# Hybrid RWKV and mLSTM block with grouped top-two mixture of experts

A Trainium2 kernel in Tile, and a series of changes to it. Each change is traced through the code, then its result is given.

The first part streams mixer weights from HBM while TensorE multiplies into PSUM banks and ScalarE and VectorE evacuate them; a router then gives each of 256 tokens two experts inside one of four groups. The printed loop takes experts 0 to 30 in an order that rotates over the groups: `up_part` projects 32 gathered tokens, further blocks in `xgo` run when the count exceeds 32 and 64, and `glu`, `down` and one-hot matmuls add the weighted result to `acc`. Gate and up weights are loaded from the SP queue into SBUF slots tracked by `gu_free`, `gu_at` and `gu_place`, and down weights follow `ring`. After the loop `norm_all` normalizes and stores every row, and `rows_out` stores the last expert's rows over them by indirect DMA. Runtime counts guard blocks through `tc.If`, and the framework derives the semaphores between engines from what each instruction reads and writes.

## The inputs

The reference program's inputs, by name, type and shape:

~~~text
x: float32 [1, 256, 2048]
p: float32 [1, 1, 256, 256]
w_in: float32 [1, 2048, 10544]
mu_shift: float32 [1, 3360]
w0: float32 [1, 1024]
w_w2: float32 [1, 64, 1024]
a0: float32 [1, 1024]
w_a2: float32 [1, 64, 1024]
w_g2: float32 [1, 160, 1024]
k_k: float32 [1, 1024]
k_a: float32 [1, 1024]
r_k: float32 [1, 16, 64]
lnx_w: float32 [1, 1024]
lnx_b: float32 [1, 1024]
conv_w: float32 [1, 4, 1024]
conv_b: float32 [1, 1024]
i_bias: float32 [1, 8]
f_bias: float32 [1, 8]
mh_w: float32 [1, 1024]
b_gate: float32 [1, 4096]
w_br: float32 [1, 1024, 2048]
w_bm: float32 [1, 1024, 2048]
w_out: float32 [1, 2048, 2048]
ln1_w: float32 [1, 2048]
ln1_b: float32 [1, 2048]
w_rg: float32 [1, 2048, 4]
b_rg: float32 [1, 4]
w_re: float32 [1, 2048, 32]
b_re: float32 [1, 32]
w_gate: float32 [1, 32, 2048, 512]
w_up: float32 [1, 32, 2048, 512]
w_down: float32 [1, 32, 512, 2048]
w_pg: float32 [1, 2048, 2048]
w_ple: float32 [1, 256, 2048]
ln2_w: float32 [1, 2048]
ln2_b: float32 [1, 2048]
~~~

## The kernel

This version passes the check below. Parts that the changes do not touch are left out, as marked.

~~~python
import math
from contextlib import ExitStack, nullcontext
import numpy as np
import concourse.bass as bass
import concourse.tile as tile
from concourse import mybir
from concourse._compat import with_exitstack
FT = mybir.dt.float32
FR = mybir.dt.float32r
I32 = mybir.dt.int32
AF = mybir.ActivationFunctionType
OP = mybir.AluOpType
AX = mybir.AxisListType
ENG = mybir.EngineType
D = 2048
T = 256
NE = 32
ALPHA = 2.0 ** 0.25
CDEC = math.exp(-0.5)
_VEC = {}
_n = 0
for _name, _w in (("mu_r", 8), ("mu_k", 8), ("mu_v", 8), ("mu_l", 3), ("w0", 8), ("a0", 8), ("k_k", 8),
# ... lines 23 to 26 left out
NVEC = _n
_CST = {}
_n = 0
for _name, _w in (("ident", 128), ("tris", 128), ("tri", 128), ("blk", 128), ("ones", 128),
                  ("io32", 32), ("eye32", 32), ("eye64", 64), ("nm1", 64), ("nm1t", 64), ("lv", 320),
                  ("row4", 2), ("tile", 1)):
    _CST[_name] = _n
    _n += _w
NCST = _n
def _constants():
# ... lines 37 to 39 left out
    def put(name, a):
        c[:, _CST[name]:_CST[name] + a.shape[1]] = a
    put("ident", p == j)
    put("tri", p <= j)
    put("tris", p < j)
# ... lines 45 to 47 left out
    k = np.arange(64)[None, :]
    put("eye64", i == k)
    put("nm1", -1.0 * ((i % 2 == 1) & (k == i - 1)))
    put("nm1t", -1.0 * ((k % 2 == 1) & (i == k - 1)))
    put("lv", np.concatenate([((i // b) % 2 == 1) & (k // b == i // b - 1) for b in (2, 4, 8, 16, 32)], 1))
    put("eye32", p % 32 == np.arange(32)[None, :])
    put("io32", np.broadcast_to(np.arange(32) - 1.0e4, (128, 32)))
    put("row4", 4 * (p + 128 * np.arange(2)[None, :]) - 4096)
    put("tile", p // 32 + 4096)
    return c
def _selectors():
    s = np.zeros((8, 8, 128), np.float32)
    for h in range(8):
        s[h, h, :] = 1.0
    return s.reshape(8, 1024)
PG_AT = (-1, 8, 10, 12, 14, 16, 18, 20, 22, 24)
NPG = 206
AHEAD = 4
SKIP_TO = 24
PLE_K = (6, 8, 8, 8)
LN2_POOL = (0, 2, 4, 6)
LAST_N = 2
HOOK_GU, HOOK_LN, HOOK_IT = (-10, -5, 1, 7), 12, 17
Y_M1, Y_TG = (0, 1), (0, 1)
Y_PRO = (1, 1, 1, 2, 1, 1, 2, 2, 1, 1, 1, 1, 1, 2, 1, 2)
def _carve(t, off, *dims, p0=0, p1=128):
    n = int(np.prod(dims))
    ap = t[p0:p1, off:off + n]
    if len(dims) > 1:
        names = "abcde"[:len(dims)]
        ap = ap.rearrange("p (%s) -> p %s" % (" ".join(names), " ".join(names)),
                          **{m: d for m, d in zip(names, dims)})
    return ap
@with_exitstack
def hybrid_block(ctx: ExitStack, tc: tile.TileContext, xt, xp, vec, cst, sel8, rows, ln1c, pt, w_lora, w_rkv, w_qk,
                 w_mv, w_o, w_gt, lw, lg1, w_br, w_bm, w_out, ifb, w_rt, b_rt, w_gate, w_up, w_down, w_pg, out,
                 dbg=None):
    nc = tc.nc
    pe, act, dve, pool, sp = nc.tensor, nc.scalar, nc.vector, nc.gpsimd, nc.sync
    mm = pe.matmul
    sb = ctx.enter_context(tc.tile_pool(name="sb", bufs=1))
    ps = ctx.enter_context(tc.tile_pool(name="ps", bufs=1, space=bass.MemoryType.PSUM))
    ctx.enter_context(tc.manual_schedule())
    def dump(name, ap):
        if dbg is not None and name in dbg:
            sp.dma_start(dbg[name], ap)
    def bank2():
        return ps.tile([128, 2, 512], FT, name="dps", tag="d", bufs=2)
    def bank():
        return ps.tile([128, 512], FT, name="mps", tag="m", bufs=4)
    def big(i, dt=FT):
        return sb.tile([128, 4096], dt, name=f"B{i}", tag=f"B{i}")
    B = [big(i, FR if i in (2, 7, 8, 9) else FT) for i in range(12)]
    M = sb.tile([128, 1024], FT, name="M")
    C = sb.tile([128, NCST], FT, name="C")
    V = sb.tile([128, NVEC], FT, name="V")
    V1 = sb.tile([128, 35], FT, name="V1")
    sm = sb.tile([128, 160], FT, name="sm")
    def passing(dt=FT):
        return sb.tile([128, 1280], dt, name="R", tag="R")
    R0 = passing()
    def cst_(name, w=None, o=0):
        return C[:, _CST[name] + o:_CST[name] + o + (w or 128)]
    def v_(name, i):
        return V[:, _VEC[name] + i:_VEC[name] + i + 1]
    ident = cst_("ident")
    bdmask = cst_("tris", 256).bitcast(I32)
    xh = _carve(B[8], 0, 16, 256)
    xl = _carve(B[9], 0, 16, 256)
# ... lines 117 to 119 left out
    xraw = _carve(B[3], 0, 16, 256)
    eps_r = sm[:, 0:1]
    eps_m = sm[:, 1:2]
    eps_l = sm[:, 2:3]
# ... lines 124 to 136 left out
    def unit(kind, srcs, nk, ncol, mv, evac):
        u = len(units)
        units.append((kind, nk, ncol, mv, evac))
        for k in range(0, nk, 2):
            loads.append([s[:, k:k + 2, :] for s in srcs])
            subs.extend([(u, k, len(loads) - 1), (u, k + 1, len(loads) - 1)])
# ... lines 143 to 166 left out
    def empty(n=1, every=False):
        while n and evacs:
            try:
                next(evacs[0])
                n -= 1
            except StopIteration:
                evacs.pop(0)
        assert n or not evacs or not every
# ... lines 175 to 190 left out
    def drain():
        empty(100, True)
        while mixers:
            try:
                next(mixers[0])
            except StopIteration:
                mixers.pop(0)
# ... lines 198 to 245 left out
    Q = _carve(F1, 1548, 2, 256)
    Kp = _carve(F1, 2060, 2, 256)
    PR = _carve(K1, 0, 2, 2, 2, 128)
# ... lines 249 to 252 left out
    QK = _carve(K1, 3072, 2, 256)
# ... lines 254 to 257 left out
    BA = _carve(K2, 0, 2, 4, 4, 128)
    TG = _carve(K0, 0, 2, 4, 2, 64)
# ... lines 260 to 267 left out
    free = {"zr": -1, "zv": -1, "Q": -1, "o": -1, "y": -1}
    def shift_mix(dst, src, mu, omu):
        act.activation(dst, src, AF.Identity, bias=0.0, scale=omu)
        dve.scalar_tensor_tensor(dst[:, 1:], src[:, :255], mu, dst[:, 1:], op0=OP.mult, op1=OP.add)
    def chunk_of(p_, c):
        return p_[:, c // 2, (c % 2) * 256:(c % 2) * 256 + 256]
    def vm(name, i):
        return v_(name, i), V1[:, _VEC[name] + i:_VEC[name] + i + 1]
# ... lines 276 to 299 left out
    def evac_v(g):
        def f(p_):
            while free["zv"] < g - 1:
                yield
            for c in range(4):
                shift_mix(zv[:, c // 2, c % 2], chunk_of(p_, c), *vm("mu_v", 2 * g + c))
                yield
            if g == 0:
                mixers.append(rwkv(0))
        return f
    def pairs(out_, lhsT, rhs):
        for i in range(2):
            r = slice(64 * i, 64 * i + 64)
            mm(out_[r], lhsT[r], rhs[r], start=True, stop=True)
# ... lines 314 to 604 left out
    def evac_o(w):
        def f(p_):
            for b in range(2):
                act.activation(so[:, 4 * w + 2 * b:4 * w + 2 * b + 2].rearrange("p c t -> p (c t)"), p_[:, b],
                               AF.Sigmoid)
                yield
            free["o"] = w
        return f
# ... lines 613 to 668 left out
        def scores_late(h):
            c, n = h // 2, slice(64 * (h % 2), 64 * (h % 2) + 64)
            held[h].append(bank())
            mm(held[h][1][:, :128], kT[n, c, 128:], qT[n, c, 128:], start=True, stop=True)
        def finish(h):
            e = ew[h % 2]
            p0, p1 = held[h]
            ed = e.rearrange("p (a b) -> p a b", b=128)
            dve.tensor_tensor(ed[:, ::2, :], ed[:, ::2, :], cst_("tri")[:, None, :].to_broadcast([128, 2, 128]),
                              op=OP.mult)
            dve.tensor_tensor(e[:, :256], e[:, :256], p0[:, :256], op=OP.mult)
            dve.tensor_tensor(e[:, 256:], e[:, 256:], p1[:, :128], op=OP.mult)
# ... lines 681 to 691 left out
        def copy_out(h):
            pn2 = held.pop(h)[1][:, 128:386].rearrange("p (s n) -> p s n", s=2)
            for tb in range(2):
                act.activation(hN[:, tb, h, :], pn2[:, tb, :128], AF.Copy, scale=den[:, tb:tb + 1])
        def spread(h):
            for tb in range(2):
                dve.bn_stats(hst, hN[:, tb, h, :])
                dve.bn_aggr(hmv[:, tb, h], hst)
# ... lines 700 to 745 left out
    def evac_gate(u):
        def f(p_):
            for c in range(4):
                i = 4 * u + c
                act.activation(gates[i // 16][:, i % 16], chunk_of(p_, c), AF.Sigmoid, bias=v_("b_gate", i))
                yield
        return f
    fl = lambda a: a.rearrange("p c t -> p (c t)")
    ym, mix, xa = [], [], []
    def evac_br(u):
        def f(p_):
            for b in range(2):
                gt = fl(gates[0][:, 4 * u + 2 * b:4 * u + 2 * b + 2])
                dve.tensor_tensor(gt, gt, p_[:, b], op=OP.mult)
                yield
        return f
    def evac_bm(u):
        def f(p_):
            if u == 0:
                mix.extend(_carve(big(i, FR), 0, 16, 256) for i in (4, 5))
            for b in range(2):
# ... lines 767 to 772 left out
                hi = fl(mix[0][:, i:i + 2])
                act.activation(hi, gr, AF.Copy)
                dve.tensor_tensor(fl(mix[1][:, i:i + 2]), gr, hi.bitcast(FT), op=OP.subtract)
                yield
        return f
    stats = _carve(sm, 16, 2, 4, 6)
    def evac_out(u):
        def f(p_):
            x1, xres = xa
            for tb in range(2):
                o = slice(512 * u, 512 * u + 512)
                dve.scalar_tensor_tensor(x1[:, tb, o], xres[:, tb, o], ALPHA, p_[:, tb], op0=OP.mult,
                                         op1=OP.add)
                dve.bn_stats(stats[:, tb, u], x1[:, tb, o])
                yield
        return f
    wg_ = [None] * 12
    def place(i):
        if wg_[i] is None:
            wg_[i] = big(i)
        return wg_[i]
    def expert(e):
        return 8 * (e % 4) + e // 4
    QS = (2, 1, 0, 3)
    gus = [(e, q) for e in range(NE) for q in QS]
    gu_free = [0, 1, 2, 3]
    gu_at, gu_place = {}, {}
    def load_gu(n=8, x=None):
        while n and gu_free and len(gu_at) < len(gus):
            n -= 1
            e, q = gus[len(gu_at)]
            gu_place[e, q] = gu_free.pop(0)
            w = gu_at[e, q] = place(gu_place[e, q])
            for j, src in enumerate((w_gate, w_up)):
                if x is None:
                    s = src[expert(e)].rearrange("(p k) f -> p (k f)", k=16)
                else:
                    s = src[bass.ds(x, 1)].rearrange("e (p k) f -> p (e k f)", k=16)
                sp.dma_start(w[:, j * 2048:j * 2048 + 2048], s[:, q * 2048:q * 2048 + 2048])
    ring = []
    for e in range(NE):
        ring += [("pg", PG_AT.index(e - 1), 0)] if e - 1 in PG_AT else []
        ring += [("dn", e, 0), ("dn", e, 1)]
    loaded, last_place = [0], []
    def item(*key):
        if key == ("dn", NE - 1, 1):
            return place(last_place[0])
        return place((10, 5, 6, 7)[ring.index(key) % 4])
    def load_items(n, used=lambda e: nullcontext()):
        for kind, e, q in ring[loaded[0]:loaded[0] + n]:
            w = item(kind, e, q)
            if kind == "dn":
              with used(e):
                  s = w_down[expert(e)].rearrange("(c p) n -> p c n", p=128)
                  w = w.rearrange("p (c n) -> p c n", c=2)
                  for c in range(2) if e == NE - 1 else (slice(0, 2),):
                      sp.dma_start(w[:, c], s[:, 2 * q:2 * q + 2][:, c])
            else:
                sp.dma_start(w[:, :18 * NPG], w_pg[e])
        loaded[0] += n
    lnr = _carve(B[11], 0, 2, 2048)
    lnc = _carve(sm, 128, 2, 16)
    def load_lnr():
        sp.dma_start(sm[:, 128:160], ln1c)
        for i in range(2):
            sp.dma_start(lnr[:, i], rows[i:i + 1, :].to_broadcast([128, 2048]))
    xm = (xh, xl)
    def u_rk(g):
        unit("T", [w_rkv[0, g], w_rkv[1, g]], 16, 512, xm, evac_rk(g))
    def u_v(g):
        unit("T", [w_rkv[2, g], w_rkv[2, g + 1]], 16, 512, xm, evac_v(g))
    def u_gt(*us):
        for u in us:
            unit("T", [w_gt[u]], 16, 512, xm, evac_gate(u))
# ... lines 847 to 887 left out
    def vec_ready():
        pool.memset(Gf.rearrange("p a b c -> p (a b c)"), 0.0)
        dve.tensor_scalar(V1[:, :27], V[:, :27], -1.0, 1.0, op0=OP.mult, op1=OP.add)
        dve.tensor_scalar(V1[:, 27:], V[:, _VEC["k_a"]:_VEC["k_a"] + 8], -1.0, 1.0, op0=OP.mult, op1=OP.add)
    def part_x(q):
        s = slice(4 * q, 4 * q + 4)
        act.activation(xh[:, s], xraw[:, s], AF.Copy)
        dve.tensor_tensor(xl[:, s], xraw[:, s], xh[:, s].bitcast(FT), op=OP.subtract)
# ... lines 896 to 933 left out
    def logits(k):
        j = k % 4
        for i in range(2):
            mm(plt[32 * j:32 * j + 32, 256 * i:256 * i + 256], wrt[:, k, 4 * i:4 * i + 32], x1T[:, k, :],
               start=k < 4 and i == 0, stop=k >= 12 and i == 1)
# ... lines 939 to 973 left out
    def ple(u, pp=None):
        n = min(NPG, D - NPG * u)
        o = slice(NPG * u, NPG * u + n)
        w, wp = (_carve(item("pg", u, 0), *a) for a in ((0, 16, NPG), (16 * NPG, 2, NPG)))
        halves = lambda b: b.rearrange("p (s n) -> p s n", s=2)[:, :, :n]
        pd = bank2() if u else None
        pp = halves(pd[:, 0] if u else pp)
        k0 = 0
        for k1 in PLE_K * (u == 0) + (16,):
            for k in range(k0, k1):
                for tb in range(2):
                    mm(pp[:, tb], x1T[:, k, tb * 128:tb * 128 + 128], w[:, k, :n], start=k == 0 and tb == 0,
                       stop=k == 15 and tb == 1)
            k0 = k1
            if k1 < 16:
                yield
        pq = halves(pd[:, 1] if u else bank())
        for tb in range(2):
            for k in range(2):
                mm(pq[:, tb], ptT[:, k, tb * 128:tb * 128 + 128], wp[:, k, :n], start=k == 0 and tb == 0,
                   stop=k == 1 and tb == 1)
        load_items(1, used)
        sg = _carve(passing(), 0, 2, NPG)[:, :, :n]
        act.activation(sg, pp, AF.Sigmoid)
        dve.tensor_tensor(sg, sg, pq, op=OP.mult)
        dve.tensor_tensor(acc[:, :, o], acc[:, :, o], sg, op=OP.add)
# ... lines 1000 to 1004 left out
    def rt(*dims):
        n = int(np.prod(dims))
        a = _carve(M, ro[0], *dims)
        ro[0] += n
        return a
    lgt = _carve(M, 0, 2, 36)
    dve.tensor_tensor(lgt, plg[:, :72].rearrange("p (s n) -> p s n", s=2),
                      brt[:, None, :].to_broadcast([128, 2, 36]), op=OP.add)
    def first_max(src, n, top, sel_):
        tmp = rt(2, n)
        t1 = rt(2, 1)
        dve.tensor_reduce(top, src, axis=AX.X, op=OP.max)
        dve.tensor_tensor(tmp, src, top.to_broadcast([128, 2, n]), op=OP.is_equal)
        dve.tensor_tensor(tmp, tmp, cst_("io32", n)[:, None, :].to_broadcast([128, 2, n]), op=OP.mult)
        dve.tensor_reduce(t1, tmp, axis=AX.X, op=OP.min)
        dve.tensor_tensor(sel_, tmp, t1.to_broadcast([128, 2, n]), op=OP.is_equal)
    gmx, gsel = rt(2, 1), rt(2, 4)
    first_max(lgt[:, :, :4], 4, gmx, gsel)
    wide = lambda a: a[:, :, :, None].to_broadcast([128, 2, 4, 8])
    tall = lambda a: a[:, :, None, :].to_broadcast([128, 2, 4, 8])
    lp, le = _carve(M, 72, 2, 4, 8), rt(2, 8)
    dve.tensor_tensor(lp, lgt[:, :, 4:].rearrange("p s (g e) -> p s g e", g=4), wide(gsel), op=OP.mult)
    dve.tensor_reduce(le, lp.rearrange("p s g e -> p s e g"), axis=AX.X, op=OP.add)
    m1, s1, m2, s2 = rt(2, 1), rt(2, 8), rt(2, 1), rt(2, 8)
    first_max(le, 8, m1, s1)
# ... lines 1030 to 1032 left out
    dve.tensor_tensor(sel12, s1, s2, op=OP.add)
    msel = _carve(sm, 64, 2, 4, 8)
    wts, rnk = (sb.tile([128, 2, 4, 8], FT, name=n) for n in ("wts", "rnk"))
    dve.tensor_tensor(msel, tall(sel12), wide(gsel), op=OP.mult)
    prk = bank()
    fe = lambda a, tb: a[:, tb].rearrange("p g e -> p (g e)")
    mm(prk[:, :32], cst_("tris"), fe(msel, 0), start=True, stop=True)
    mm(prk[:, 32:64], cst_("ones"), fe(msel, 0), start=True, stop=False)
    mm(prk[:, 32:64], cst_("tris"), fe(msel, 1), start=False, stop=True)
    mm(prk[:, 64:96], cst_("ones"), fe(msel, 0), start=True, stop=False)
    mm(prk[:, 64:96], cst_("ones"), fe(msel, 1), start=False, stop=True)
    next(ple0)
    eg, gw = rt(2, 4), rt(2, 1)
    dve.tensor_tensor(eg, lgt[:, :, :4], gmx.to_broadcast([128, 2, 4]), op=OP.subtract)
    act.activation(eg, eg, AF.Exp)
    ee, w1, w2 = rt(2, 1), rt(2, 1), rt(2, 1)
    dve.tensor_tensor(ee, m2, m1, op=OP.subtract)
    act.activation(ee, ee, AF.Exp)
    dve.scalar_tensor_tensor(rnk.rearrange("p s g e -> p (s g e)"), msel.rearrange("p s g e -> p (s g e)"), -1.0e4,
                             prk[:, :64], op0=OP.mult, op1=OP.add)
    cnt = sb.tile([1, 32], I32, name="cnt")
    dve.tensor_copy(cnt, prk[0:1, 64:96])
    nxt = V[0:1, 128:160].bitcast(I32)
    def plan():
        z, a, f, x = (V[0:1, 32 * i:32 * i + 32] for i in range(4))
        order = lambda t: t.rearrange("p (a b) -> p b a", a=4)
        plain = lambda t: t.rearrange("p (b a) -> p b a", a=4)
        dve.tensor_scalar(plain(z), order(cnt), 0.0, None, op0=OP.is_equal)
        dve.tensor_scalar(plain(x), order(cst_("io32", 32)[0:1]), 10001.0, None, op0=OP.add)
        dve.memset(a, 0.0)
        n = slice(1, SKIP_TO)
        dve.memset(z[:, 1:2], 0.0)
        dve.tensor_tensor(a[:, n], z[:, 2:SKIP_TO + 1], z[:, n], op=OP.is_gt)
        dve.tensor_tensor(a[:, n], a[:, n], z[:, 3:SKIP_TO + 2], op=OP.is_gt)
        dve.tensor_tensor(f[:, 1:31], z[:, 2:32], a[:, 0:30], op=OP.max)
        dve.tensor_scalar(f[:, 1:31], f[:, 1:31], -1.0, 1.0, op0=OP.mult, op1=OP.add)
        dve.tensor_tensor(f[:, 1:31], f[:, 1:31], x[:, 2:32], op=OP.mult)
        dve.tensor_tensor(a[:, 1:30], a[:, 1:30], x[:, 3:32], op=OP.mult)
        dve.tensor_tensor(nxt[:, 1:31], f[:, 1:31], a[:, 1:31], op=OP.add)
    def expert_weights():
        dve.tensor_reduce(gw, eg, axis=AX.X, op=OP.add)
        dve.reciprocal(gw, gw)
        dve.tensor_scalar(w1, ee, 1.0, None, op0=OP.add)
        dve.reciprocal(w1, w1)
        dve.tensor_tensor(w1, w1, gw, op=OP.mult)
        dve.tensor_tensor(w2, w1, ee, op=OP.mult)
        dve.tensor_tensor(s1, s1, w1.to_broadcast([128, 2, 8]), op=OP.mult)
        dve.tensor_tensor(s2, s2, w2.to_broadcast([128, 2, 8]), op=OP.mult)
        dve.tensor_tensor(wt12, s1, s2, op=OP.add)
        dve.tensor_tensor(wts, tall(wt12), wide(gsel), op=OP.mult)
    xg = _carve(B[11], 0, 16, 128)
    yq = _carve(B[11], 2048, 2048)
    OH = _carve(M, 0, 2, 128)
    hb = _carve(M, 768, 128)
    OHo = _carve(M, 896, 2, 32)
    OHn = _carve(M, 960, 2, 32)
    rsh = sm[:, 12:14]
    wsl, wsl2 = sm[:, 14:15], V1[:, 17:18]
    xgo = [_carve(C, _CST[n], 16, 32) for n in ("eye64", "tris")]
    hbo = [_carve(sm, 32, 128), _carve(V, 0, 128)]
    def gather(oh, dst, n):
        for k0 in range(0, 16, 4):
            pf = bank().rearrange("p (k s) -> p k s", k=4)[:, :, :n]
            for k in range(4):
                kc = k0 + k
                for tb in range(2):
                    mm(pf[:, k, :], x1[:, tb, kc * 128:kc * 128 + 128], oh[:, tb, :], start=tb == 0, stop=tb == 1)
            act.activation(dst[:, k0:k0 + 4, :], pf, AF.Copy)
    def hot_quad(e0):
        dve.tensor_tensor(OH.rearrange("p s (e n) -> p s e n", e=4),
                          rnk[:, :, :, e0 // 4, None].to_broadcast([128, 2, 4, 32]),
                          cst_("io32", 32)[:, None, None, :].to_broadcast([128, 2, 4, 32]), op=OP.is_equal)
    def gather_quad(e0, lo=0):
        gather(OH[:, :, lo:], xg[:, :, lo:], 128 - lo)
        dve.tensor_tensor(OH.rearrange("p s (e n) -> p s e n", e=4), OH.rearrange("p s (e n) -> p s e n", e=4),
                          wts[:, :, :, e0 // 4, None].to_broadcast([128, 2, 4, 32]), op=OP.mult)
    def up_part(e, q, xs, pu):
        w = _carve(gu_at[e, q], 0, 2, 4, 512)
        for k in range(4):
            for j in range(4):
                mm(pu[32 * j:32 * j + 32].rearrange("p (a f) -> p a f", a=2), xs[:, 4 * q + k, :],
                   w[:, :, k, 128 * j:128 * j + 128], start=q == QS[0] and k == 0,
                   stop=q == QS[-1] and k == 3)
    def glu(pu, dst):
        act.activation(dst, pu[:, :128], AF.Sigmoid)
        dve.tensor_tensor(dst, dst, pu[:, :128], op=OP.mult)
        dve.tensor_tensor(dst, dst, pu[:, 128:256], op=OP.mult)
    def turn_h(h):
        ph = bank()
        pe.transpose(ph[:, :128], h, ident)
        act.activation(h, ph[:, :128], AF.Copy)
        return h
    def down(e, hT_, pd=None, cs=range(4)):
        pd = bank() if pd is None else pd
        for c in cs:
            w = _carve(item("dn", e, c // 2), 0, 2, 2048)
            for j in range(4):
                mm(pd[32 * j:32 * j + 32, :], hT_[:, 32 * c:32 * c + 32], w[:, c % 2, 512 * j:512 * j + 512],
                   start=c == 0, stop=c == 3)
        return pd
    def weights(sw, swt):
        pw = bank()
        for tb in range(2):
            pe.transpose(pw[:, tb * 128:tb * 128 + 128], sw[:, tb, :], ident)
        act.activation(swt, pw[:, :256], AF.Copy)
        return pw
    def scatter():
        SWT = _carve(passing(), 0, 256)
        weights(OH, SWT)
        yield
        for j in range(4):
            pt_, o = bank2(), slice(512 * j, 512 * j + 512)
            for tb in range(2):
                mm(pt_[:, tb, :], SWT[:, tb * 128:tb * 128 + 128], yq[:, o], start=True, stop=True)
            dve.tensor_tensor(acc[:, :, o], acc[:, :, o], pt_, op=OP.add)
    def hot(dst, e, base, n):
        dve.tensor_scalar(rsh, rnk[:, :, e % 4, e // 4], float(-base), None, op0=OP.add)
        for tb in range(2):
            dve.tensor_scalar(dst[:, tb, :].rearrange("p (j n) -> p j n", j=n),
                              cst_("io32", 32)[:, None, :].to_broadcast([128, n, 32]), rsh[:, tb:tb + 1], None,
                              op0=OP.is_equal)
    def pick(oh, src=None, yo=None):
        src = x1 if src is None else src
        yo = _carve(passing(), 0, 512) if yo is None else yo
        pz = bank()
        for tb in range(2):
            for j in range(4):
                mm(pz[32 * j:32 * j + 32, :], oh[:, tb, :], src[:, tb, 512 * j:512 * j + 512], start=tb == 0,
                   stop=tb == 1)
        act.activation(yo, pz, AF.Copy)
        return yo
    def turn(yo, dst):
        pz = bank()
        for i in range(4):
            pe.transpose(pz[:, 128 * i:128 * i + 128], yo[:, 128 * i:128 * i + 128], ident)
        act.activation(dst.rearrange("p (j i) s -> p i j s", i=4),
                       pz.rearrange("p (i j s) -> p i j s", i=4, s=32), AF.Copy)
    def gather_over(e, base, dst):
        hot(OHo, e, base, 1)
        turn(pick(OHo), dst)
    def hot_over(e, base, r, at=512):
        oh = _carve(r, at, 2, 128)
        hot(oh, e, base, 4)
        return oh.bitcast(FT)
    def turn_over(e, oh, ws, pw=None):
        pw = bank() if pw is None else pw
        for tb in range(2):
            pe.transpose(pw[:, tb * 128:tb * 128 + 128], oh[:, tb], ident)
        for tb in range(2):
            mm(pw[:, 256:257], oh[:, tb], wts[:, tb, e % 4, e // 4:e // 4 + 1], start=tb == 0, stop=tb == 1)
        dve.tensor_copy(ws, pw[:, 256:257])
        return pw
    def put_over(pw, r):
        act.activation(_carve(r, 1024, 256), pw[:, :256], AF.Copy)
    def weights_over(e, base, r):
        put_over(turn_over(e, hot_over(e, base, r), wsl), r)
    def scatter_over(pd, r, zs, ws=wsl):
        yh, yl, oht = _carve(r, 0, 512), _carve(r, 512, 512), _carve(r, 1024, 256)
        act.activation(yh, pd, AF.Copy, scale=ws)
        dve.scalar_tensor_tensor(yl, pd, ws, yh.bitcast(FT), op0=OP.mult, op1=OP.subtract)
        for tb in range(2):
            pz = [bank() if z is None else z for z in zs[4 * tb:4 * tb + 4]]
            for y in (yh, yl):
                for j, z in enumerate(pz):
                    q = slice(32 * j, 32 * j + 32)
                    mm(z, oht[q, tb * 128:tb * 128 + 128], y[q], start=y is yh, stop=y is yl)
            for j, z in enumerate(pz):
                o = slice(512 * j, 512 * j + 512)
                dve.tensor_tensor(acc[:, tb, o], acc[:, tb, o], z, op=OP.add)
    def block_over(e, base, h):
        r = passing(FR)
        pd = down(e, turn_h(h))
        weights_over(e, base, r)
        scatter_over(pd, r, [None] * 8)
    def rest(e, c0, base):
        if base < T:
            with tc.If(c0 > base):
                gather_over(e, base, xgo[0])
                pu = bank()
                for q in QS:
                    up_part(e, q, xgo[0], pu[:, :256])
                glu(pu, hbo[0])
                block_over(e, base, hbo[0])
                rest(e, c0, base + 32)
    def count(e, **kw):
        return nc.values_load(cnt[0:1, expert(e):expert(e) + 1], min_val=0, max_val=256,
                              skip_runtime_bounds_check_because="a count of 256 tokens", **kw)
    def used(e):
        return tc.If(count(e, engines=(ENG.SP,)) > 0)
    lr = _carve(yq, 0, 512)
    lj = _carve(yq, 512, 2, 512)
    same = _carve(yq, 1536, 128)
    oh_l = _carve(yq, 1664, 2, 128)
    ar = _carve(M, 256, 512)
    wrow, idx = V1[:, 3:4], V1[:, 4:5].bitcast(I32)
    mvj, dj, sj, mrow, rrow, stj = V1[:, 5:7], V1[:, 7:8], V1[:, 8:9], V1[:, 9:10], V1[:, 10:11], V1[:, 11:17]
    def last_ready():
        pool.memset(lr, 0.0)
        for j in range(4):
            sp.dma_start(lr[32 * j:32 * j + 2], rows[2:4, 512 * j:512 * j + 512])
        dve.tensor_copy(same.rearrange("p (j n) -> p j n", j=4),
                        cst_("eye32", 32)[:, None, :].to_broadcast([128, 4, 32]))
    def spread_rows(ln2):
        r = passing(FR)
        rh, rl, sel = _carve(r, 0, 512), _carve(r, 512, 512), _carve(r, 1024, 2, 128)
        act.activation(rh, lr, AF.Copy)
        dve.tensor_tensor(rl, lr, rh.bitcast(FT), op=OP.subtract)
        dve.tensor_copy(sel, cst_("eye32", 2)[:, :, None].to_broadcast([128, 2, 128]))
        yield
        for j in range(4):
            n = slice(32 * j, 32 * j + 2)
            for i in range(2):
                pz = bank()
                mm(pz, sel[n, i, :], rh[n], start=True, stop=False)
                mm(pz, sel[n, i, :], rl[n], start=False, stop=True)
                act.activation(ln2[:, i, 512 * j:512 * j + 512], pz, AF.Copy)
                dve.tensor_copy(lj[32 * j:32 * j + 32, i], pz[32 * j:32 * j + 32])
            yield
    def norm_all(ln2, ob):
        for tb in range(2):
            for u in range(4):
                dve.bn_stats(stats[:, tb, u], acc[:, tb, 512 * u:512 * u + 512])
            dve.bn_aggr(mv[:, tb], stats[:, tb])
            act.activation(mv[:, tb, 1:2], mv[:, tb, 1:2], AF.Sqrt, bias=eps_l)
        for tb in range(2):
            dve.reciprocal(mv[:, tb, 1:2], mv[:, tb, 1:2])
        yield
        for tb in range(2):
            for u in range(4):
                o = slice(512 * u, 512 * u + 512)
                a, z = acc[:, tb, o], ob[:, tb, o]
                dve.scalar_tensor_tensor(z, a, mv[:, tb, 0:1], ln2[:, 0, o], op0=OP.subtract, op1=OP.mult)
                if 4 * tb + u in LN2_POOL:
                    act.activation(z, z, AF.Copy, scale=mv[:, tb, 1:2])
                    pool.tensor_tensor(z, z, ln2[:, 1, o], op=OP.add)
                else:
                    dve.scalar_tensor_tensor(z, z, mv[:, tb, 1:2], ln2[:, 1, o], op0=OP.mult, op1=OP.add)
                if u == 3:
                    sp.dma_start(out[tb * 128:tb * 128 + 128, :], ob[:, tb])
                yield
    def rows_ready(base):
        hot(oh_l, NE - 1, base, 4)
        pick(oh_l[:, :, :32], acc, ar)
        pw = bank()
        for tb in range(2):
            mm(pw[:, :1], oh_l[:, tb, :], wts[:, tb, (NE - 1) % 4, (NE - 1) // 4, None], start=tb == 0, stop=tb == 1)
        for tb in range(2):
            mm(pw[:, 1:2], oh_l[:, tb, :], cst_("row4", 1, tb), start=tb == 0, stop=tb == 1)
        dve.tensor_copy(wrow, pw[:, :1])
        dve.tensor_tensor(idx, pw[:, 1:2], cst_("tile", 1), op=OP.add)
    def rows_out(pd):
        z = _carve(passing(), 0, 512)
        dve.scalar_tensor_tensor(z, pd, wrow, ar, op0=OP.mult, op1=OP.add)
        dve.bn_stats(stj, z)
        dve.bn_aggr(mvj, stj)
        pz = bank()
        mm(pz[:, :1], same, mvj[:, :1], start=True, stop=True)
        dve.scalar_tensor_tensor(dj, pz[:, :1], -0.25, mvj[:, :1], op0=OP.mult, op1=OP.add)
        dve.scalar_tensor_tensor(sj, dj, dj, mvj[:, 1:2], op0=OP.mult, op1=OP.add)
        mm(pz[:, 1:2], same, sj, start=True, stop=True)
        dve.tensor_scalar(mrow, pz[:, :1], 0.25, None, op0=OP.mult)
        act.activation(rrow, pz[:, 1:2], AF.Sqrt, scale=0.25, bias=eps_l)
        dve.scalar_tensor_tensor(z, z, mrow, lj[:, 0], op0=OP.subtract, op1=OP.mult)
        dve.reciprocal(rrow, rrow)
        dve.scalar_tensor_tensor(z, z, rrow, lj[:, 1], op0=OP.mult, op1=OP.add)
        pool.indirect_dma_start(out=out.rearrange("t (j n) -> (t j) n", j=4),
                                out_offset=bass.IndirectOffsetOnAxis(ap=idx, axis=0), in_=z, in_offset=None,
                                bounds_check=4 * T - 1, oob_is_err=False)
    hot_quad(0)
    yo = pick(OH[:, :, :32])
    c0 = count(0)
    next(ple0)
    turn(yo, xg[:, :, :32])
    next(ple0)
    expert_weights()
    plan()
    with tc.If(c0 > 32):
        gather_over(0, 32, xgo[0])
        with tc.If(c0 > 64):
            gather_over(0, 64, xgo[1])
    for e in range(NE - 1):
        i = e % 4
        with tc.If(c0 > 96):
            rest(e, c0, 96)
            gather_over(e, 32, xgo[0])
            gather_over(e, 64, xgo[1])
        sr = iter(())
        if e < NE - 2:
            hot(OHo, e + 1, 32, 1)
            hot(OHn, e + 1, 64, 1)
        else:
            ln2 = _carve(place((10, 5, 6, 7)[(len(ring) - 1) % 4]), 0, 2, 2048)
            sr = spread_rows(ln2)
        if e:
            pu, pu2 = bank2(), bank2()
        pus = [pu[:, 0, :256], pu[:, 1, :256], pu2[:, 0, :256]]
        some = lambda: tc.If(c0 > 0) if e else nullcontext()
        for q in QS:
            with some():
                up_part(e, q, xg[:, :, 32 * i:32 * i + 32], pus[0])
                if q == QS[-1]:
                    glu(pus[0], hb)
            with tc.If(c0 > 32):
                up_part(e, q, xgo[0], pus[1])
                with tc.If(c0 > 64):
                    up_part(e, q, xgo[1], pus[2])
            gu_free.append(gu_place[e, q])
            if e == 0:
                load_gu()
            next(sr, None)
        list(sr)
        if e == 0:
            list(ple0)
            gather_quad(0, 32)
        with tc.If(c0 > 32):
            glu(pus[1], hbo[0])
            with tc.If(c0 > 64):
                glu(pus[2], hbo[1])
        if e:
            v = nc.values_load(nxt[0:1, e:e + 1], min_val=0, max_val=NE, engines=(ENG.SP,),
                               skip_runtime_bounds_check_because="an expert, or 0")
            with tc.If(v > 0):
                load_gu(4, nc.s_assert_within(v - 1, 0, NE - 1, skip_runtime_bounds_check_because="v is positive"))
        if e == NE - 2:
            last_place.append(gu_free.pop())
            load_items(2, used)
        c1 = count(e + 1)
        if e < NE - 2:
            ry = passing()
            with tc.If(c1 > 32):
                yo = pick(OHo, None, _carve(ry, 0, 512))
                with tc.If(c1 > 64):
                    yo2 = pick(OHn, None, _carve(ry, 512, 512))
                    turn(yo2, xgo[1])
                turn(yo, xgo[0])
        pd = down(e, turn_h(hb))
        zs = [None, pu2[:, 0], None, None, None, None, pu2[:, 1], pu2[:, 0]]
        if e == NE - 2:
            pul, zs[1] = pu2[:, 0, :256], None
            up_part(e + 1, QS[0], xg[:, :, 96:], pul)
        if e >= NE - 4:
            r = passing(FR)
            weights_over(e, 0, r)
            if e == NE - 2:
                up_part(e + 1, QS[1], xg[:, :, 96:], pul)
            scatter_over(pd, r, [None] * 8)
        if e == NE - 2:
            up_part(e + 1, QS[2], xg[:, :, 96:], pul)
        for j in range(4 if e < NE - 4 else 0):
            src, dst = pd[32 * j:32 * j + 32, :], yq[32 * i:32 * i + 32, 512 * j:512 * j + 512]
            act.activation(dst, src, AF.Copy)
        r = passing(FR)
        oh = hot_over(e, 32, r)
        oh2 = hot_over(e, 64, r, 0)
        with tc.If(c0 > 32):
            turn_h(hbo[0])
            put_over(turn_over(e, oh, wsl), r)
            with tc.If(c0 > 64):
                turn_over(e, oh2, wsl2, pu[:, 1])
                down(e, turn_h(hbo[1]), pu[:, 0])
            down(e, hbo[0], pu2[:, 1])
        if e < NE - 3:
            load_items(2, used)
        with tc.If(c0 > 32):
            scatter_over(pu2[:, 1], r, zs)
            with tc.If(c0 > 64):
                put_over(pu[:, 1], r)
                scatter_over(pu[:, 0], r, [None] * 8, wsl2)
        c0 = c1
        if i == 3:
            sc = scatter()
            next(sc)
            hot_quad(e + 1)
            gather_quad(e + 1)
            list(sc)
        if e == NE - 4:
            last_ready()
            rows_ready(0)
        if e in PG_AT:
            list(ple(PG_AT.index(e)))
            if e == PG_AT[-1]:
                gu_free.append(4)
    e = NE - 1
    ob = _carve(item("dn", NE - 2, 0), 0, 2, 2048)
    na = norm_all(ln2, ob)
    next(na)
    pd = bank()
    up_part(e, QS[3], xg[:, :, 96:], pul)
    for _ in range(LAST_N):
        next(na)
    glu(pul, hb)
    hT = turn_h(hb)
    act.activation(sm[:, 15:16], one_c, AF.Sqrt)
    list(na)
    down(e, hT, pd)
    rows_out(pd)
    def rest_last(base):
        if base < T:
            with tc.If(c0 > base):
                gather_over(e, base, xgo[0])
                pu = bank()
                for q in QS:
                    up_part(e, q, xgo[0], pu[:, :256])
                glu(pu, hbo[0])
                rows_ready(base)
                rows_out(down(e, turn_h(hbo[0])))
                rest_last(base + 32)
    rest_last(32)
def _layout(i):
    f = lambda n: np.asarray(i[n])[0]
    A = np.ascontiguousarray
    perm = (16 * np.arange(128)[None, :] + np.arange(16)[:, None]).reshape(-1)
    kp = lambda w, n: A(w.reshape(n, 128, w.shape[1]).transpose(1, 0, 2))
    tiles = lambda w, c: A(np.stack([kp(w[:, o:o + c], w.shape[0] // 128) for o in range(0, w.shape[1], c)]))
    x, p, w_in = np.asarray(i["x"])[0], f("p"), f("w_in")
    a = {}
    a["xt"] = kp(x.T, 16)
    a["xp"] = A(x[:, perm])
    cols = {"mu_l": np.zeros(384, np.float32)}
    mu = f("mu_shift")
    cols["mu_r"], cols["mu_k"], cols["mu_v"] = mu[:1024], mu[1024:2048], mu[2048:3072]
    cols["mu_l"][:288] = mu[3072:]
    for n in ("w0", "a0", "k_k", "k_a", "lnx_w", "lnx_b", "conv_b", "mh_w", "b_gate"):
        cols[n] = f(n)
    cols["r_k"] = f("r_k").reshape(-1)
    for j in range(4):
        cols["cw%d" % j] = f("conv_w")[j]
    vec = np.zeros((128, NVEC), np.float32)
    for n, v in cols.items():
        vec[:, _VEC[n]:_VEC[n] + v.size // 128] = v.reshape(-1, 128).T
    a["vec"] = vec
    a["cst"] = _constants()
    a["sel8"] = _selectors()
    a["ln1c"] = A(np.concatenate([f("ln1_w").reshape(128, 16), f("ln1_b").reshape(128, 16)], 1))
    a["rows"] = A(np.stack([f("ln1_w")[perm], f("ln1_b")[perm], f("ln2_w"), f("ln2_b")]))
    a["pt"] = kp(p.T, 2)
    lora = np.zeros((D, 384), np.float32)
    lora[:, :288] = w_in[:, 3072:3360]
    lora[:, 288:296] = w_in[:, 5408:5416]
    lora[:, 320:328] = w_in[:, 5416:5424]
    a["w_lora"] = kp(lora, 16)
    a["w_rkv"] = A(tiles(w_in[:, :3072], 256).reshape(3, 4, 128, 16, 256))
    a["w_qk"] = tiles(w_in[:, 3360:4384], 512)
    a["w_mv"] = tiles(w_in[:, 4384:5408], 512)
    a["w_o"] = tiles(w_in[:, 5424:6448], 512)
    a["w_gt"] = tiles(w_in[:, 6448:], 512)
    low = np.concatenate([np.concatenate([f("w_w2"), f("w_a2")], 0).reshape(128, 4, 256),
                          f("w_g2")[:128].reshape(128, 4, 256)], 2)
    a["lw"] = A(low.transpose(1, 0, 2))
    a["lg1"] = A(f("w_g2")[128:].reshape(32, 4, 256).transpose(1, 0, 2))
    a["w_br"] = tiles(f("w_br"), 512)
    a["w_bm"] = tiles(f("w_bm"), 512)
    a["w_out"] = tiles(f("w_out")[:, perm], 512)
    a["ifb"] = A(np.concatenate([f("i_bias"), f("f_bias")])[None])
    a["w_rt"] = A(np.concatenate([f("w_rg"), f("w_re")], 1).reshape(128, 16, 36))
    a["b_rt"] = A(np.concatenate([f("b_rg"), f("b_re")])[None])
    for n in ("w_gate", "w_up", "w_down"):
        a[n] = A(f(n))
    n = -(-D // NPG)
    wpg, wpl = np.zeros((128, 16, n * NPG), np.float32), np.zeros((128, 2, n * NPG), np.float32)
    wpg[:, :, :D], wpl[:, :, :D] = f("w_pg").reshape(128, 16, D), kp(f("w_ple"), 2)
    cut = lambda w, m: w.reshape(128, m, n, NPG).transpose(2, 0, 1, 3).reshape(n, 128, m * NPG)
    a["w_pg"] = A(np.concatenate([cut(wpg, 16), cut(wpl, 2)], 2))
    return a
_INS = ["xt", "xp", "vec", "cst", "sel8", "rows", "ln1c", "pt", "w_lora", "w_rkv", "w_qk", "w_mv", "w_o", "w_gt", "lw",
        "lg1", "w_br", "w_bm", "w_out", "ifb", "w_rt", "b_rt", "w_gate", "w_up", "w_down", "w_pg"]
_OUTS = [((256, 2048), "float32")]
def kernel(**inputs):
# ... lines 1501 to 1508 left out
    for name in _INS:
        a = laid[name]
        arrays[f"in_{name}_dram"] = a
        args.append(nc.dram_tensor(f"in_{name}_dram", a.shape, _mybir.dt.from_np(a.dtype), kind="ExternalInput").ap())
    for i, (shape, dtype) in enumerate(_OUTS):
        dt = _mybir.dt.from_np(_np.dtype(dtype))
        args.append(nc.dram_tensor(f"out_{i}_dram", shape, dt, kind="ExternalOutput").ap())
# ... lines 1516 to 1521 left out
~~~

## The check

Each version is built for the chip and then run in the instruction-level simulator with its race detector on. The run must end, and the outputs must be finite and agree with the reference within bounds. A version can fail by a data race (a PSUM bank conflict among them), a semaphore race, a deadlock, NaN or inf, wrong values, a read of memory that it has not written, or a refusal by the build. The simulator fills memory that was never written with NaN and refuses most reads of bytes that still belong to an earlier tile. Tile gives a tile its slot at its first write; tiles of one tag take their slots in the order in which the code first writes them, while other ready work may be reordered; a deadlock over slots is found when the kernel is built.

## Change 1, to the kernel above

~~~diff
--- before.py
+++ after.py
@@ -66,7 +66,7 @@
 SKIP_TO = 24
 PLE_K = (6, 8, 8, 8)
 LN2_POOL = (0, 2, 4, 6)
-LAST_N = 2
+LAST_N = (2, 2, 2)
 HOOK_GU, HOOK_LN, HOOK_IT = (-10, -5, 1, 7), 12, 17
 Y_M1, Y_TG = (0, 1), (0, 1)
 Y_PRO = (1, 1, 1, 2, 1, 1, 2, 2, 1, 1, 1, 1, 1, 2, 1, 2)
@@ -1224,7 +1224,7 @@
     same = _carve(yq, 1536, 128)
     oh_l = _carve(yq, 1664, 2, 128)
     ar = _carve(M, 256, 512)
-    wrow, idx = V1[:, 3:4], V1[:, 4:5].bitcast(I32)
+    at_rows = {NE - 2: (V1[:, 18:19], V1[:, 19:20].bitcast(I32)), NE - 1: (V1[:, 3:4], V1[:, 4:5].bitcast(I32))}
     mvj, dj, sj, mrow, rrow, stj = V1[:, 5:7], V1[:, 7:8], V1[:, 8:9], V1[:, 9:10], V1[:, 10:11], V1[:, 11:17]
     def last_ready():
         pool.memset(lr, 0.0)
@@ -1270,34 +1270,41 @@
                 if u == 3:
                     sp.dma_start(out[tb * 128:tb * 128 + 128, :], ob[:, tb])
                 yield
-    def rows_ready(base):
-        hot(oh_l, NE - 1, base, 4)
+    def rows_ready(e, base):
+        w, idx = at_rows[e]
+        hot(oh_l, e, base, 4)
         pick(oh_l[:, :, :32], acc, ar)
         pw = bank()
         for tb in range(2):
-            mm(pw[:, :1], oh_l[:, tb, :], wts[:, tb, (NE - 1) % 4, (NE - 1) // 4, None], start=tb == 0, stop=tb == 1)
+            mm(pw[:, :1], oh_l[:, tb, :], wts[:, tb, e % 4, e // 4, None], start=tb == 0, stop=tb == 1)
         for tb in range(2):
             mm(pw[:, 1:2], oh_l[:, tb, :], cst_("row4", 1, tb), start=tb == 0, stop=tb == 1)
-        dve.tensor_copy(wrow, pw[:, :1])
+        dve.tensor_copy(w, pw[:, :1])
         dve.tensor_tensor(idx, pw[:, 1:2], cst_("tile", 1), op=OP.add)
-    def rows_out(pd):
-        z = _carve(passing(), 0, 512)
-        dve.scalar_tensor_tensor(z, pd, wrow, ar, op0=OP.mult, op1=OP.add)
+    def rows_norm(e, pd, z):
+        dve.scalar_tensor_tensor(z, pd, at_rows[e][0], ar, op0=OP.mult, op1=OP.add)
         dve.bn_stats(stj, z)
         dve.bn_aggr(mvj, stj)
+        yield
         pz = bank()
         mm(pz[:, :1], same, mvj[:, :1], start=True, stop=True)
         dve.scalar_tensor_tensor(dj, pz[:, :1], -0.25, mvj[:, :1], op0=OP.mult, op1=OP.add)
         dve.scalar_tensor_tensor(sj, dj, dj, mvj[:, 1:2], op0=OP.mult, op1=OP.add)
+        yield
         mm(pz[:, 1:2], same, sj, start=True, stop=True)
         dve.tensor_scalar(mrow, pz[:, :1], 0.25, None, op0=OP.mult)
         act.activation(rrow, pz[:, 1:2], AF.Sqrt, scale=0.25, bias=eps_l)
         dve.scalar_tensor_tensor(z, z, mrow, lj[:, 0], op0=OP.subtract, op1=OP.mult)
         dve.reciprocal(rrow, rrow)
         dve.scalar_tensor_tensor(z, z, rrow, lj[:, 1], op0=OP.mult, op1=OP.add)
+    def rows_put(e, z):
         pool.indirect_dma_start(out=out.rearrange("t (j n) -> (t j) n", j=4),
-                                out_offset=bass.IndirectOffsetOnAxis(ap=idx, axis=0), in_=z, in_offset=None,
+                                out_offset=bass.IndirectOffsetOnAxis(ap=at_rows[e][1], axis=0), in_=z, in_offset=None,
                                 bounds_check=4 * T - 1, oob_is_err=False)
+    def rows_out(e, pd):
+        z = _carve(passing(), 0, 512)
+        list(rows_norm(e, pd, z))
+        rows_put(e, z)
     hot_quad(0)
     yo = pick(OH[:, :, :32])
     c0 = count(0)
@@ -1368,16 +1375,17 @@
         pd = down(e, turn_h(hb))
         zs = [None, pu2[:, 0], None, None, None, None, pu2[:, 1], pu2[:, 0]]
         if e == NE - 2:
-            pul, zs[1] = pu2[:, 0, :256], None
+            pul, zs = pu2[:, 0, :256], [None] * 8
+            z0 = _carve(C, _CST["eye64"], 512)
+            rn = rows_norm(e, pd, z0)
+            next(rn)
+            next(rn)
             up_part(e + 1, QS[0], xg[:, :, 96:], pul)
-        if e >= NE - 4:
+            list(rn)
+        elif e >= NE - 4:
             r = passing(FR)
             weights_over(e, 0, r)
-            if e == NE - 2:
-                up_part(e + 1, QS[1], xg[:, :, 96:], pul)
             scatter_over(pd, r, [None] * 8)
-        if e == NE - 2:
-            up_part(e + 1, QS[2], xg[:, :, 96:], pul)
         for j in range(4 if e < NE - 4 else 0):
             src, dst = pd[32 * j:32 * j + 32, :], yq[32 * i:32 * i + 32, 512 * j:512 * j + 512]
             act.activation(dst, src, AF.Copy)
@@ -1407,25 +1415,26 @@
             list(sc)
         if e == NE - 4:
             last_ready()
-            rows_ready(0)
+            rows_ready(NE - 2, 0)
         if e in PG_AT:
             list(ple(PG_AT.index(e)))
             if e == PG_AT[-1]:
                 gu_free.append(4)
     e = NE - 1
+    rows_ready(e, 0)
     ob = _carve(item("dn", NE - 2, 0), 0, 2, 2048)
     na = norm_all(ln2, ob)
     next(na)
-    pd = bank()
-    up_part(e, QS[3], xg[:, :, 96:], pul)
-    for _ in range(LAST_N):
-        next(na)
+    for q in range(1, 4):
+        up_part(e, QS[q], xg[:, :, 96:], pul)
+        for _ in range(LAST_N[q - 1]):
+            next(na)
     glu(pul, hb)
     hT = turn_h(hb)
     act.activation(sm[:, 15:16], one_c, AF.Sqrt)
     list(na)
-    down(e, hT, pd)
-    rows_out(pd)
+    rows_put(NE - 2, z0)
+    rows_out(e, down(e, hT))
     def rest_last(base):
         if base < T:
             with tc.If(c0 > base):
@@ -1434,8 +1443,8 @@
                 for q in QS:
                     up_part(e, q, xgo[0], pu[:, :256])
                 glu(pu, hbo[0])
-                rows_ready(base)
-                rows_out(down(e, turn_h(hbo[0])))
+                rows_ready(e, base)
+                rows_out(e, down(e, turn_h(hbo[0])))
                 rest_last(base + 32)
     rest_last(32)
 def _layout(i):
~~~

This change sends the first 32 tokens of expert `NE - 2` through the row-wise norm and indirect store, and issues the remaining `up_part` calls of expert `NE - 1` after the loop. Two things are to be checked: whether the `acc` rows that `rows_ready(NE - 2, 0)` copies into `ar` are already final, and whether `z0`, which shares bytes with `xgo[0]`, stays intact until `rows_put` reads it.

`gsel` is one-hot over four groups, and `wts` and `msel` are multiplied by `wide(gsel)`, so a token's two experts share `e % 4`. Expert 30 is in group 2. The expert before it there is 26: its overflow blocks are added in iteration 26, its first block by `scatter()` at `e = 27`. `PG_AT` ends at 24. After the copy at `e == NE - 4`, expert 29, of group 1, adds only zeros to these rows. So `ar` lacks nothing but expert 30's own term.

In iteration 30 the `up_part` calls on `xgo[0]` precede `rows_norm`, and `turn(yo, xgo[0])` needs `e < NE - 2`. `z0` ends at column 1215 of `C`, just before `row4`. The next writer of its bytes is `rest_last`, after `rows_put`.

`rows_ready(e, 0)` rewrites `ar` once `z0` holds its sum. With `zs` all None, no `start=True` matmul enters `pul`'s bank, so `QS[1]` to `QS[3]` accumulate on. `list(na)` completes the stores of all rows, then `rows_put` replaces expert 30's.

Verdict: it passes the check.

Result: the version passed the check.

## Change 2, on top of change 1

~~~diff
--- before.py
+++ after.py
@@ -1323,43 +1323,38 @@
             rest(e, c0, 96)
             gather_over(e, 32, xgo[0])
             gather_over(e, 64, xgo[1])
-        sr = iter(())
         if e < NE - 2:
             hot(OHo, e + 1, 32, 1)
-            hot(OHn, e + 1, 64, 1)
         else:
             ln2 = _carve(place((10, 5, 6, 7)[(len(ring) - 1) % 4]), 0, 2, 2048)
             sr = spread_rows(ln2)
+            next(sr)
         if e:
             pu, pu2 = bank2(), bank2()
         pus = [pu[:, 0, :256], pu[:, 1, :256], pu2[:, 0, :256]]
-        some = lambda: tc.If(c0 > 0) if e else nullcontext()
-        for q in QS:
-            with some():
+        if e == NE - 2:
+            list(sr)
+        with tc.If(c0 > 0) if e else nullcontext():
+            for q in QS:
                 up_part(e, q, xg[:, :, 32 * i:32 * i + 32], pus[0])
-                if q == QS[-1]:
-                    glu(pus[0], hb)
+                with tc.If(c0 > 32):
+                    up_part(e, q, xgo[0], pus[1])
+                    with tc.If(c0 > 64):
+                        up_part(e, q, xgo[1], pus[2])
+                gu_free.append(gu_place[e, q])
+                if e == 0:
+                    load_gu()
+            glu(pus[0], hb)
+            if e == 0:
+                list(ple0)
+                gather_quad(0, 32)
             with tc.If(c0 > 32):
-                up_part(e, q, xgo[0], pus[1])
+                glu(pus[1], hbo[0])
                 with tc.If(c0 > 64):
-                    up_part(e, q, xgo[1], pus[2])
-            gu_free.append(gu_place[e, q])
-            if e == 0:
-                load_gu()
-            next(sr, None)
-        list(sr)
-        if e == 0:
-            list(ple0)
-            gather_quad(0, 32)
-        with tc.If(c0 > 32):
-            glu(pus[1], hbo[0])
-            with tc.If(c0 > 64):
-                glu(pus[2], hbo[1])
+                    glu(pus[2], hbo[1])
         if e:
-            v = nc.values_load(nxt[0:1, e:e + 1], min_val=0, max_val=NE, engines=(ENG.SP,),
-                               skip_runtime_bounds_check_because="an expert, or 0")
-            with tc.If(v > 0):
-                load_gu(4, nc.s_assert_within(v - 1, 0, NE - 1, skip_runtime_bounds_check_because="v is positive"))
+            with used(e + 1):
+                load_gu(4)
         if e == NE - 2:
             last_place.append(gu_free.pop())
             load_items(2, used)
~~~

This change puts one `tc.If(c0 > 0)` around an expert's up projection, loads the next weights under `used(e + 1)`, finishes `spread_rows` earlier and drops `hot(OHn, e + 1, 64, 1)`. Two things are to be checked: whether every `up_part` finds its expert's weights in its `gu_at` slots when some counts are zero, and whether `OHn` holds expert `e + 1`'s selection when `pick(OHn, ...)` reads it.

In iteration `e` of 1 or more, expert `e`'s slots return to `gu_free` and `gus[len(gu_at)]` is expert `e + 1`, so `load_gu(4)` copies that expert's own four parts. `used(e + 1)` skips the copy at count zero, and `c0 = c1` carries that count to the next `tc.If(c0 > 0)`, which skips the reads. Expert 31's `up_part` has no guard, but without tokens its `idx` is at least 4096, beyond `bounds_check=4 * T - 1`. The weights are right wherever they count.

`OHn` is columns 960 to 1023 of `M`. From its definition to the end of `hybrid_block` the code is printed in full, and the deleted `hot(OHn, e + 1, 64, 1)` was the line that wrote the selection. `pick(OHn, None, ...)` still runs under `tc.If(c1 > 64)`, so `turn(yo2, xgo[1])` stores rows mixed by unrelated values.

Next iteration, `xgo[1]` feeds `pus[2]`, `hbo[1]` and `pu[:, 0]`, while `hot_over(e, 64, r, 0)` names the right tokens. Above 96 tokens `gather_over(e, 64, xgo[1])` replaces the rows; with 65 to 96, ranks 64 onward receive another input's result.

Verdict: it gives wrong values.

Result: the version gave wrong values.

~~~text
output 0 (1, 256, 2048): relative error 1.680e-01 (under 2e-2 is asked for); farthest at (0, 254, 787): -2.672898769378662 for 2.5781219005584717
~~~

## Change 3, to the kernel above

~~~diff
--- before.py
+++ after.py
@@ -1323,36 +1323,33 @@
         else:
             ln2 = _carve(place((10, 5, 6, 7)[(len(ring) - 1) % 4]), 0, 2, 2048)
             sr = spread_rows(ln2)
+            next(sr)
         if e:
             pu, pu2 = bank2(), bank2()
         pus = [pu[:, 0, :256], pu[:, 1, :256], pu2[:, 0, :256]]
-        some = lambda: tc.If(c0 > 0) if e else nullcontext()
-        for q in QS:
-            with some():
+        if e == NE - 2:
+            list(sr)
+        with tc.If(c0 > 0) if e else nullcontext():
+            for q in QS:
                 up_part(e, q, xg[:, :, 32 * i:32 * i + 32], pus[0])
-                if q == QS[-1]:
-                    glu(pus[0], hb)
+                with tc.If(c0 > 32):
+                    up_part(e, q, xgo[0], pus[1])
+                    with tc.If(c0 > 64):
+                        up_part(e, q, xgo[1], pus[2])
+                gu_free.append(gu_place[e, q])
+                if e == 0:
+                    load_gu()
+            glu(pus[0], hb)
+            if e == 0:
+                list(ple0)
+                gather_quad(0, 32)
             with tc.If(c0 > 32):
-                up_part(e, q, xgo[0], pus[1])
+                glu(pus[1], hbo[0])
                 with tc.If(c0 > 64):
-                    up_part(e, q, xgo[1], pus[2])
-            gu_free.append(gu_place[e, q])
-            if e == 0:
-                load_gu()
-            next(sr, None)
-        list(sr)
-        if e == 0:
-            list(ple0)
-            gather_quad(0, 32)
-        with tc.If(c0 > 32):
-            glu(pus[1], hbo[0])
-            with tc.If(c0 > 64):
-                glu(pus[2], hbo[1])
+                    glu(pus[2], hbo[1])
         if e:
-            v = nc.values_load(nxt[0:1, e:e + 1], min_val=0, max_val=NE, engines=(ENG.SP,),
-                               skip_runtime_bounds_check_because="an expert, or 0")
-            with tc.If(v > 0):
-                load_gu(4, nc.s_assert_within(v - 1, 0, NE - 1, skip_runtime_bounds_check_because="v is positive"))
+            with used(e + 1):
+                load_gu(4)
         if e == NE - 2:
             last_place.append(gu_free.pop())
             load_items(2, used)
~~~

This change puts one `tc.If(c0 > 0)` around an expert's up projection, loads the next gate and up weights under `used(e + 1)` instead of by `nxt`, and finishes `spread_rows` before the projection. Two things are to be checked: whether every executed `up_part` whose result counts reads its own expert's weights, and whether code outside the guard stays correct when `hb` and `pus[0]` are not written.

At `e = 0` each `gu_free.append(gu_place[e, q])` is followed by `load_gu()`, which loads expert 1's part without a condition. From `e = 1`, at least four slots are free and `gus[len(gu_at)]` is expert `e + 1`, so `load_gu(4)`, with `x` None, copies that expert's own weights. A zero count skips the copy through `used(e + 1)`, and the next `tc.If(c0 > 0)`, on the same count, skips the reads. Expert 31's unguarded `up_part` may then read older weights, but without tokens `idx` is at least 4096 and the store drops it.

The up projection in `pus[0]` is read only by `glu(pus[0], hb)`, inside the guard. `down(e, turn_h(hb))` always runs; `hb` is written unconditionally at `e = 0`, so an empty expert works on old finite values. An unselected token's `rnk` is a rank of 0 or more, while `io32` spans -10000 to -9969, so that expert's one-hot columns are zero. `scatter` multiplies by zeros, and for experts 28 to 30 `wsl` is zero.

Counts above 32 are also above 0, so the nested `glu` calls run. `list(sr)` completes `ln2` and `lj` before `norm_all`.

Verdict: it passes the check.

Result: the version passed the check.

## Change 4, on top of change 3

~~~diff
--- before.py
+++ after.py
@@ -797,17 +797,14 @@
     gus = [(e, q) for e in range(NE) for q in QS]
     gu_free = [0, 1, 2, 3]
     gu_at, gu_place = {}, {}
-    def load_gu(n=8, x=None):
+    def load_gu(n=8):
         while n and gu_free and len(gu_at) < len(gus):
             n -= 1
             e, q = gus[len(gu_at)]
             gu_place[e, q] = gu_free.pop(0)
             w = gu_at[e, q] = place(gu_place[e, q])
             for j, src in enumerate((w_gate, w_up)):
-                if x is None:
-                    s = src[expert(e)].rearrange("(p k) f -> p (k f)", k=16)
-                else:
-                    s = src[bass.ds(x, 1)].rearrange("e (p k) f -> p (e k f)", k=16)
+                s = src[expert(e)].rearrange("(p k) f -> p (k f)", k=16)
                 sp.dma_start(w[:, j * 2048:j * 2048 + 2048], s[:, q * 2048:q * 2048 + 2048])
     ring = []
     for e in range(NE):
@@ -1052,23 +1049,6 @@
                              prk[:, :64], op0=OP.mult, op1=OP.add)
     cnt = sb.tile([1, 32], I32, name="cnt")
     dve.tensor_copy(cnt, prk[0:1, 64:96])
-    nxt = V[0:1, 128:160].bitcast(I32)
-    def plan():
-        z, a, f, x = (V[0:1, 32 * i:32 * i + 32] for i in range(4))
-        order = lambda t: t.rearrange("p (a b) -> p b a", a=4)
-        plain = lambda t: t.rearrange("p (b a) -> p b a", a=4)
-        dve.tensor_scalar(plain(z), order(cnt), 0.0, None, op0=OP.is_equal)
-        dve.tensor_scalar(plain(x), order(cst_("io32", 32)[0:1]), 10001.0, None, op0=OP.add)
-        dve.memset(a, 0.0)
-        n = slice(1, SKIP_TO)
-        dve.memset(z[:, 1:2], 0.0)
-        dve.tensor_tensor(a[:, n], z[:, 2:SKIP_TO + 1], z[:, n], op=OP.is_gt)
-        dve.tensor_tensor(a[:, n], a[:, n], z[:, 3:SKIP_TO + 2], op=OP.is_gt)
-        dve.tensor_tensor(f[:, 1:31], z[:, 2:32], a[:, 0:30], op=OP.max)
-        dve.tensor_scalar(f[:, 1:31], f[:, 1:31], -1.0, 1.0, op0=OP.mult, op1=OP.add)
-        dve.tensor_tensor(f[:, 1:31], f[:, 1:31], x[:, 2:32], op=OP.mult)
-        dve.tensor_tensor(a[:, 1:30], a[:, 1:30], x[:, 3:32], op=OP.mult)
-        dve.tensor_tensor(nxt[:, 1:31], f[:, 1:31], a[:, 1:31], op=OP.add)
     def expert_weights():
         dve.tensor_reduce(gw, eg, axis=AX.X, op=OP.add)
         dve.reciprocal(gw, gw)
@@ -1085,9 +1065,8 @@
     OH = _carve(M, 0, 2, 128)
     hb = _carve(M, 768, 128)
     OHo = _carve(M, 896, 2, 32)
-    OHn = _carve(M, 960, 2, 32)
     rsh = sm[:, 12:14]
-    wsl, wsl2 = sm[:, 14:15], V1[:, 17:18]
+    wsl = sm[:, 14:15]
     xgo = [_carve(C, _CST[n], 16, 32) for n in ("eye64", "tris")]
     hbo = [_carve(sm, 32, 128), _carve(V, 0, 128)]
     def gather(oh, dst, n):
@@ -1170,26 +1149,18 @@
     def gather_over(e, base, dst):
         hot(OHo, e, base, 1)
         turn(pick(OHo), dst)
-    def hot_over(e, base, r, at=512):
-        oh = _carve(r, at, 2, 128)
+    def weights_over(e, base, r):
+        oh = _carve(r, 512, 2, 128)
         hot(oh, e, base, 4)
-        return oh.bitcast(FT)
-    def turn_over(e, oh, ws, pw=None):
-        pw = bank() if pw is None else pw
-        for tb in range(2):
-            pe.transpose(pw[:, tb * 128:tb * 128 + 128], oh[:, tb], ident)
-        for tb in range(2):
-            mm(pw[:, 256:257], oh[:, tb], wts[:, tb, e % 4, e // 4:e // 4 + 1], start=tb == 0, stop=tb == 1)
-        dve.tensor_copy(ws, pw[:, 256:257])
-        return pw
-    def put_over(pw, r):
-        act.activation(_carve(r, 1024, 256), pw[:, :256], AF.Copy)
-    def weights_over(e, base, r):
-        put_over(turn_over(e, hot_over(e, base, r), wsl), r)
-    def scatter_over(pd, r, zs, ws=wsl):
+        oh = oh.bitcast(FT)
+        pw = weights(oh, _carve(r, 1024, 256))
+        for tb in range(2):
+            mm(pw[:, 256:257], oh[:, tb, :], wts[:, tb, e % 4, e // 4:e // 4 + 1], start=tb == 0, stop=tb == 1)
+        dve.tensor_copy(wsl, pw[:, 256:257])
+    def scatter_over(pd, r, zs):
         yh, yl, oht = _carve(r, 0, 512), _carve(r, 512, 512), _carve(r, 1024, 256)
-        act.activation(yh, pd, AF.Copy, scale=ws)
-        dve.scalar_tensor_tensor(yl, pd, ws, yh.bitcast(FT), op0=OP.mult, op1=OP.subtract)
+        act.activation(yh, pd, AF.Copy, scale=wsl)
+        dve.scalar_tensor_tensor(yl, pd, wsl, yh.bitcast(FT), op0=OP.mult, op1=OP.subtract)
         for tb in range(2):
             pz = [bank() if z is None else z for z in zs[4 * tb:4 * tb + 4]]
             for y in (yh, yl):
@@ -1305,7 +1276,6 @@
     turn(yo, xg[:, :, :32])
     next(ple0)
     expert_weights()
-    plan()
     with tc.If(c0 > 32):
         gather_over(0, 32, xgo[0])
         with tc.If(c0 > 64):
@@ -1316,10 +1286,8 @@
             rest(e, c0, 96)
             gather_over(e, 32, xgo[0])
             gather_over(e, 64, xgo[1])
-        sr = iter(())
         if e < NE - 2:
             hot(OHo, e + 1, 32, 1)
-            hot(OHn, e + 1, 64, 1)
         else:
             ln2 = _carve(place((10, 5, 6, 7)[(len(ring) - 1) % 4]), 0, 2, 2048)
             sr = spread_rows(ln2)
@@ -1355,15 +1323,12 @@
             load_items(2, used)
         c1 = count(e + 1)
         if e < NE - 2:
-            ry = passing()
             with tc.If(c1 > 32):
-                yo = pick(OHo, None, _carve(ry, 0, 512))
+                turn(pick(OHo), xgo[0])
                 with tc.If(c1 > 64):
-                    yo2 = pick(OHn, None, _carve(ry, 512, 512))
-                    turn(yo2, xgo[1])
-                turn(yo, xgo[0])
+                    gather_over(e + 1, 64, xgo[1])
         pd = down(e, turn_h(hb))
-        zs = [None, pu2[:, 0], None, None, None, None, pu2[:, 1], pu2[:, 0]]
+        zs = [pu[:, 1], pu2[:, 0], None, None, None, None, pu2[:, 1], pu[:, 1]]
         if e == NE - 2:
             pul, zs[1] = pu2[:, 0, :256], None
             up_part(e + 1, QS[0], xg[:, :, 96:], pul)
@@ -1379,13 +1344,10 @@
             src, dst = pd[32 * j:32 * j + 32, :], yq[32 * i:32 * i + 32, 512 * j:512 * j + 512]
             act.activation(dst, src, AF.Copy)
         r = passing(FR)
-        oh = hot_over(e, 32, r)
-        oh2 = hot_over(e, 64, r, 0)
         with tc.If(c0 > 32):
             turn_h(hbo[0])
-            put_over(turn_over(e, oh, wsl), r)
+            weights_over(e, 32, r)
             with tc.If(c0 > 64):
-                turn_over(e, oh2, wsl2, pu[:, 1])
                 down(e, turn_h(hbo[1]), pu[:, 0])
             down(e, hbo[0], pu2[:, 1])
         if e < NE - 3:
@@ -1393,8 +1355,8 @@
         with tc.If(c0 > 32):
             scatter_over(pu2[:, 1], r, zs)
             with tc.If(c0 > 64):
-                put_over(pu[:, 1], r)
-                scatter_over(pu[:, 0], r, [None] * 8, wsl2)
+                weights_over(e, 64, r)
+                scatter_over(pu[:, 0], r, [None] * 8)
         c0 = c1
         if i == 3:
             sc = scatter()
~~~

This change removes `plan`, `OHn`, `wsl2` and the split overflow helpers, builds each overflow block's weights in `weights_over` when needed, and puts `pu[:, 1]` into `zs`. Two things are to be checked: whether every PSUM bank named in `zs` has had its last read before `scatter_over` writes it, and whether `r`, `wsl` and `OHo` are reused by the second block only after the first block's last read.

`zs` names `pu[:, 1]`, `pu2[:, 0]` and `pu2[:, 1]`. `glu(pus[1], hbo[0])` and `glu(pus[2], hbo[1])` read the up projections out of the first two before the overflow `down` calls, and the second block's transposes no longer go to `pu[:, 1]`. `pu2[:, 1]` carries the first block's result; `yh` and `yl` read it before any matmul of `scatter_over`, and it is target 6, in the second `tb` pass. `pu[:, 1]` is targets 0 and 7, one per pass, with an add to `acc` between. `pu[:, 0]`, the second block's result, is absent. At `e == NE - 2`, `zs[1]` is None, which spares `pul` in `pu2[:, 0]`.

`weights_over(e, 64, r)` follows the first `scatter_over`. Its `oh` takes columns 512 to 767 of `r`, last read as `yl`; its transposes take 1024 to 1279, last read as `oht`. `wsl` was last read to form `yl`. `gather_over(e + 1, 64, xgo[1])` rewrites `OHo` after `turn(pick(OHo), xgo[0])` has issued its matmuls.

Each reuse is a write after a read in traced order, and the generated semaphores hold the write for the read.

Verdict: it passes the check.

Result: the version passed the check.
